# A change to a kernel

A Trainium2 kernel in raw Bass. Each change is traced through the code before it is run; then its result is given, and at the end why.

## The inputs

From the reference program:

~~~python
D_MODEL = 1024
BATCH = 1
SEQ = 256
DEPTH = 1
MEM_LEN = 256
N_BRANCH = 3
MIX_W = D_MODEL // 2
CONV_K = 3
SB_HEADS = 8
SB_HEAD_DIM = MIX_W // SB_HEADS
SB_BLOCK = 128
RET_HEADS = 4
RET_HEAD_DIM = MIX_W // RET_HEADS
RET_CHUNK = 128
XA_HEADS = 4
XA_HEAD_DIM = D_MODEL // XA_HEADS
D_FF = 4 * D_MODEL
ROPE_BASE = 10000.0
EPS = 1e-6
SPLIT_POINTS = tuple(MIX_W * i for i in range(1, 11))
IN_COLS = 10 * MIX_W + N_BRANCH * D_MODEL
DEPTH_2 = 2
N_A_LAYERS = DEPTH_2 // 2
N_B_LAYERS = DEPTH_2 - N_A_LAYERS
DN_ALPHA = (2 * DEPTH_2) ** 0.25
DN_BETA = (8 * DEPTH_2) ** -0.25
SSD_EXPAND = 2
SSD_D_INNER = SSD_EXPAND * D_MODEL
SSD_HEAD_DIM = 64
SSD_N_HEADS = SSD_D_INNER // SSD_HEAD_DIM
SSD_N_GROUPS = 8
SSD_HEADS_PER_GROUP = SSD_N_HEADS // SSD_N_GROUPS
SSD_D_STATE = 128
SSD_CONV = 4
SSD_CHUNK = 128
SSD_GN = SSD_N_GROUPS * SSD_D_STATE
SSD_CONV_DIM = SSD_D_INNER + 2 * SSD_GN
SSD_IN_DIM = 2 * SSD_D_INNER + 2 * SSD_GN + SSD_N_HEADS
SSD_DT_MIN = 0.001
def setup_inputs(seed=0):
    out = dict(first_inputs(seed))
    for name, value in second_inputs(seed + 1).items():
        if name != "x":
            out[name + "_2"] = value
    return out
def setup_inputs(seed=0):
    import zlib
    import numpy as np
    out = dict(_drawn_inputs(seed))
    spreads = {}
    factors = {'b_gate': 8.0,
     'conv_b': 5.17,
     'ret_norm_g': 8.0,
     'norm_xa_g': 8.0,
     'norm_mem_g': 8.0,
     'norm_mlp_g': 3.18,
     'ssd_conv_b_2': 5.761,
     'ssd_D_2': 3.034,
     'ssd_norm_g_2': 7.69,
     'kv_norm_g_2': 8.0,
     'q_norm_g_2': 8.0,
     'ffn_conv_b_2': 6.644}
    for name, (base, spread) in spreads.items():
        noise = np.random.default_rng([zlib.crc32(name.encode()), seed]).standard_normal(out[name].shape)
        drawn = base * np.exp(spread * noise) if base else spread * noise
        out[name] = __import__('jax').numpy.asarray(drawn.astype(out[name].dtype))
    for name, factor in factors.items():
        out[name] = (out[name] * factor).astype(out[name].dtype)
    return out
~~~

## The kernel

This version passes the check below. Parts that the changes do not touch are left out, as marked.

~~~python
import math
from contextlib import ExitStack
import concourse.bass as bass
import numpy as np
from concourse import mybir
F32 = mybir.dt.float32
F32R = mybir.dt.float32r
I32 = mybir.dt.int32
ALU = mybir.AluOpType
ACT = mybir.ActivationFunctionType
AX_X = mybir.AxisListType.X
P = 128
T = 256
NT = T // P
D = 1024
KD = D // P
MIX = D // 2
SB_HEADS, SB_DIM = 8, 64
RET_HEADS, RET_DIM = 4, 128
XA_HEADS, XA_DIM = 4, 256
D_FF = 4 * D
INNER = 2 * D
SSD_HEADS, SSD_P, SSD_GROUPS = 32, 64, 8
XBC = INNER + 2 * SSD_GROUPS * P
MLA_HEADS, NOPE, ROPE = 8, 128, 64
Q_RANK, KV_RANK = 384, 256
FFN = 2816
FFN_TILES = FFN // P
ALPHA = 4 ** 0.25
RMS_EPS, LN_EPS = 1e-6, 1e-5
TRI = 3 * P
SLOTS = 3
# ... lines 33 to 39 stand in the diff
    for h in range(SSD_HEADS):
        steps.append(("head", h))
        if h % 8 == 2 and h > 8:
            steps += [("none", 0), ("norm", h // 8 - 1)]
        if h % 8 == 3 and h > 8:
            steps += [("none", 0), ("yT", h // 8 - 1)]
    steps.append(("tail", SSD_HEADS))
# ... lines 47 to 53 stand in the diff
    c = np.zeros((P, C_END), np.float32)
# ... lines 55 to 63 stand in the diff
    a[:, A_M3:A_D3] = np.concatenate([strict, np.ones((P, P)), strict], 1)
    gamma = np.log1p(-np.exp2(-5.0 - np.arange(RET_HEADS)))
    for h in range(RET_HEADS):
        rel = np.arange(T)[None, :] - i[:, None]
        decay = np.where(rel >= 0, np.exp(np.maximum(rel, 0) * gamma[h]), 0.0) * RET_DIM ** -0.5
        a[:, A_D3 + h * TRI:A_D3 + (h + 1) * TRI] = np.concatenate([decay, decay[:, :P]], 1)
    half = RET_DIM // 2
    inv = np.float32(10000.0) ** (-np.arange(0, RET_DIM, 2, dtype=np.float32) / np.float32(RET_DIM))
    ang = (np.arange(T, dtype=np.float32)[:, None] * inv[None, :]).astype(np.float64).reshape(NT, P, half)
# ... lines 73 to 78 left out
class Plan:
# ... lines 80 to 82 left out
        self.use = {}
        self.turn, self.summed = 0, 0
    def unit(self, key, w, k0, kt, c0, n):
        assert key not in self.at, key
        self.at[key] = len(self.units)
        self.units.append((w.rearrange("(k p) n -> p k n", p=P)[:, k0:k0 + kt, c0:c0 + n], kt, n))
    def gemm(self, key, unit, bank=None):
        if bank is None:
            bank, self.turn = self.turn, (self.turn + 1) % 4
        assert key not in self.use, key
        self.use[key] = (bank, self.drains[bank], ("unit", self.at[unit]))
        self.drains[bank] += 1
    def small(self, key, bank):
        assert key not in self.use, key
        self.use[key] = (bank, self.drains[bank], ("fill", self.fills[bank]))
        self.drains[bank] += 1
        self.fills[bank] += 1
    def named(self, key, bank, signal, value):
        assert key not in self.use, key
        self.use[key] = (bank, self.drains[bank], (signal, value))
        self.drains[bank] += 1
    def sums(self, name, last, banks):
# ... lines 105 to 118 left out
def plan(w):
# ... lines 120 to 122 left out
    SQ, SK, SV, RET, CB, CC, CH, GATE = (MIX * j for j in (3, 4, 5, 6, 0, 1, 2, 10))
# ... lines 124 to 314 left out
def build(nc, w, out):
    plan_ = plan(w)
    use, at, units = plan_.use, plan_.at, plan_.units
    ctx = ExitStack()
    with ctx:
        def sb(name, shape, dt=F32):
            return ctx.enter_context(nc.sbuf_tensor(name, shape, dt))
        def sem(name):
            return ctx.enter_context(nc.semaphore(name))
        raw = [sb(f"raw{i}", [P, UNIT]) for i in range(SLOTS)]
        whi = [sb(f"whi{i}", [P, UNIT], F32R) for i in range(SLOTS)]
        wlo = [sb(f"wlo{i}", [P, UNIT], F32R) for i in range(SLOTS)]
# ... lines 327 to 333 stand in the diff
        rows = sb("rows", [P, 4, D])
        xn = sb("xn", [P, NT, D])
        bn = sb("bn", [P, 8, 2, 6])
        mv = sb("mv", [P, 8, 2])
        msq, ms, rstd, mhalf = (sb(n, [P, 8]) for n in ("msq", "ms", "rstd", "mhalf"))
        nmx, rsum, rinv = (sb(n, [P, 2, 2]) for n in ("nmx", "rsum", "rinv"))
        ang, turns = sb("ang", [P, NT, 32]), sb("turns", [P, NT, 32])
# ... lines 341 to 350 stand in the diff
            n = int(np.prod(shape))
            assert off + n <= ARENA, (off, n)
            v = arena[:, off:off + n]
# ... lines 354 to 360 stand in the diff
        sqT, skT, svN = room(3200, 4, T), room(4224, 4, T), room(5248, NT, MIX)
        rN = [room(6272 + 1024 * r, NT, MIX) for r in range(4)]
        uT = room(10368, 4, T + 2)
        ccT = [room(11400 + 512 * b, 2, T) for b in range(2)]
        S0 = 12424
# ... lines 366 to 369 left out
        rqT, rkT, ropet = room(S0, 4, T), room(S0 + 1024, 4, T), room(S0 + 2048, 2, MIX)
# ... lines 371 to 386 left out
        bcT, xsN, szN = room(0, 16, T), room(4096, NT, INNER), room(8192, NT, INNER)
# ... lines 388 to 391 left out
        dec = [room(14336 + TRI * b, TRI) for b in range(3)] + [crow[:, :]]
# ... lines 393 to 400 left out
        bank = [ctx.enter_context(nc.psum_tensor(f"bank{i}", [P, 512], F32)) for i in range(8)]
        landed = [sem(f"landed{i}") for i in range(SLOTS)]
        hi_split, lo_split = sem("hi_split"), sem("lo_split")
        unit_used = sem("unit_used")
        bank_summed = sem("bank_summed")
        filled = [sem(f"filled{i}") for i in range(8)]
        drained = [sem(f"drained{i}") for i in range(8)]
        x_in = [sem(f"x_in{t}") for t in range(NT)]
        ident_in = sem("ident_in")
        cst_in, cst_a_in, pv_in = sem("cst_in"), sem("cst_a_in"), sem("pv_in")
        mem_in, small_in, pos_in = sem("mem_in"), sem("small_in"), sem("pos_in")
        row_in = [sem(f"row_in{s}") for s in range(4)]
        act_step, dve_step = sem("act_step"), sem("dve_step")
        pool_step = sem("pool_step")
        x_hi = sem("x_hi")
# ... lines 416 to 428 stand in the diff
        def view(buf, kt, n):
            return buf[:, 0:kt * n].rearrange("p (k n) -> p k n", k=kt)
        def wait_bank(eng, key):
            b, _, (kind, n) = use[key]
            if kind == "unit":
                eng.wait_ge(unit_used, n + 1)
            elif kind == "fill":
                eng.wait_ge(filled[b], n + 1)
            else:
                eng.wait_ge({"sb_av": sb_av, "ssd_y": ssd_y, "m_o": m_o, "bank_summed": bank_summed}[kind], n)
            return bank[b]
# ... lines 440 to 450 stand in the diff
        mlp0 = plan_.mlp["unit"]
        @block.sync
        def _(sp):
            x_tiles = w["x"][0].rearrange("(t p) n -> p t n", p=P)
            sp.dma_start(xn[:, 0, :], x_tiles[:, 0, :]).then_inc(x_in[0], 16)
# ... lines 456 to 491 left out
        def _(pool):
            def row(slot, vector, n=D):
# ... lines 494 to 520 left out
            pool.dma_start(cst[:, C_TRI:], w["constants"][:, C_TRI:]).then_inc(cst_in, 16)
# ... lines 522 to 567 left out
        def _(act):
            A = nc.scalar.activation
            steps, parts, nxt = [0], [0], [0]
            def mark(ins):
                ins.then_inc(act_step, 1)
                steps[0] += 1
            def chain(ins):
                mark(ins)
                act.wait_ge(act_step, steps[0])
            def split(u, rounds=0):
# ... lines 578 to 581 left out
                A(whi[u % SLOTS][:, 0:kt * n], raw[u % SLOTS][:, 0:kt * n], ACT.Copy).then_inc(hi_split, 1)
# ... lines 583 to 586 left out
            def part(dst, src):
                A(dst, src, ACT.Copy).then_inc(x_hi, 1)
                parts[0] += 1
            def part_bank(dst, key, n=2):
                part(dst, pair(wait_bank(act, key), n))
            def copy_bank(dst, key, src):
                b = wait_bank(act, key)
                A(dst, src(b), ACT.Copy).then_inc(drained[use[key][0]], 1)
# ... lines 595 to 598 left out
            act.dma_start(ident, w["constants"][:, C_IDENT:C_TRI]).then_inc(ident_in, 16)
# ... lines 600 to 602 left out
            for name, dst in (("sq", sqT), ("sk", skT)):
                for j in range(2):
                    hi()
                    copy_bank(dst[:, 2 * j:2 * j + 2, :], (name, j), pair)
                    if (name, j) == ("sk", 1):
# ... lines 608 to 617 stand in the diff
            nc.scalar.preload_act_table_set("natural_log_exp_and_others")
            hi()
            for t in range(NT):
                copy_bank(svN[:, t, :], ("sv", t), lambda b: b[:, :])
            for k in range(14):
                hi()
                if k < SB_HEADS:
# ... lines 625 to 628 left out
                    A(t_, t_, ACT.Ln, bias=1.0).then_inc(sb_ln, 1)
                if 1 <= k <= SB_HEADS:
                    wait_drained(act, ("bet", k - 1))
                    a = sb_a[(k - 1) % 2]
                    A(a, a, ACT.Exp).then_inc(sb_exp, 1)
# ... lines 634 to 648 left out
            for n in range(3):
                for hf in range(2):
                    for g in range(3):
# ... lines 652 to 656 left out
                        if g < 2:
# ... lines 658 to 663 left out
                            A(sig[g][:, 1, :], b[:, T:2 * T], ACT.Sigmoid, bias=pv[:, col + 1:col + 2])\
                                .then_inc(drained[use[("gate", n, hf, g)][0]], 1)
                        if step == 2:
                            A(rgs, rN[3], ACT.Sigmoid).then_inc(rg_sig, 1)
# ... lines 668 to 692 left out
            for k in range(XA_HEADS + 3):
# ... lines 694 to 696 left out
                if 1 <= k <= XA_HEADS:
# ... lines 698 to 700 left out
                    for t in range(NT):
                        e = A(xp[i % 2][:, t, :], b[:, T * t:T * t + T], ACT.Exp, bias=nmx[:, i % 2, t:t + 1],
                              scale=XA_DIM ** -0.5, accum_out=rsum[:, i % 2, t:t + 1])
                    e.then_inc(drained[use[("xs", i)][0]], 1)
# ... lines 705 to 711 left out
            def mlp_group(g, i=0):
# ... lines 713 to 715 left out
                A(up_r[g % 3], pair(b), ACT.Relu).then_inc(drained[g % 3], 1)
                act.wait_ge(drained[g % 3], i + use[key][1] + 1)
                A(up_s[g % 3], up_r[g % 3], ACT.Square).then_inc(up_sq, 1)
                act.wait_ge(up_sq, i * 3 + g + 1)
                A(r_hi[:, 2 * (g % 3):2 * (g % 3) + 2, :], up_s[g % 3], ACT.Copy).then_inc(x_hi, 1)
# ... lines 721 to 740 left out
            def ssd_silu(m):
                dst = bcT[:, 2 * m:2 * m + 2, :] if m < 8 else sxT[m % 2]
                act.wait_ge(s_conv, m + 1)
                A(dst, scv[m % 2], ACT.Silu).then_inc(s_silu, 1)
            def xs_copy(j):
                copy_bank(xsN[:, :, 256 * j:256 * j + 256], ("xsN", j), pair)
            for m in range(16):
# ... lines 748 to 755 left out
                for ct in range(2):
                    A(scv[m % 2][:, ct, :], b[:, T * ct:T * ct + T], ACT.Identity, scale=pv[:, 96 + tile + ct:97 + tile + ct],
                      bias=pv[:, 520 + tile + ct:521 + tile + ct])
                A(spad[m % 2][:, :, 3:3 + T], pair(b), ACT.Copy).then_inc(drained[use[key][0]], 1)
                if m == 0:
                    wait_drained(act, "dt")
                    chain(A(dtv[:, :, :], dtb[:, :, :], ACT.Abs))
                    chain(A(dtv[:, :, :], dtv[:, :, :], ACT.Exp, scale=-1.0))
                    A(dtv[:, :, :], dtv[:, :, :], ACT.Ln, bias=1.0).then_inc(dt_log, 1)
                    act.wait_ge(small_in, 96)
# ... lines 766 to 772 stand in the diff
            xs_copy(6)
            nc.scalar.preload_act_table_set("exp_and_others")
            for u in range(SSD_UNITS):
# ... lines 776 to 794 stand in the diff
                            tile = 4 * (h % 2) + 2 * j
                            if h >= 2:
                                act.wait_ge(unit_used, at[("so", h - 2, 1)] + 1)
                            part_bank(r_hi[:, tile:tile + 2, :], ("yT", h, j))
                if u == 0:
                    xs_copy(7)
            def ffn_first(layer, g, x, i=0):
# ... lines 802 to 807 left out
                for ct in range(2):
                    tile = FFN_TILES * x + 2 * g + ct
                    wcol, bcol = 128 + 132 * layer + 88 + tile, 392 + 44 * layer + tile
                    A(fcv[p_][x][:, ct, :], b[:, T * ct:T * ct + T], ACT.Identity, scale=pv[:, bass.ds(i * 4 + wcol, 1)],
                      bias=pv[:, bass.ds(i * 4 + bcol, 1)])
                A(fpad[p_][x][:, :, 2:2 + T], pair(b), ACT.Copy).then_inc(drained[use[key][0]], 1)
            def ffn_silu(layer, g, i=0):
                act.wait_ge(f_conv, i * 4 + 22 * layer + 2 * g + 1)
                A(fcv[g % 2][0], fcv[g % 2][0], ACT.Silu).then_inc(f_silu, 1)
            def ffn_part(layer, g, i=0):
                act.wait_ge(f_prod, i * 2 + 11 * layer + g + 1)
                A(r_hi[:, 2 * (g % 2):2 * (g % 2) + 2, :], fcv[g % 2][0], ACT.Copy).then_inc(x_hi, 1)
# ... lines 820 to 904 left out
        def _(dve):
            V = nc.vector
            steps, parts, nxt, powers = [0], [0], [0], [0]
            def mark(ins):
                ins.then_inc(dve_step, 1)
                steps[0] += 1
            def chain(ins):
                mark(ins)
                dve.wait_ge(dve_step, steps[0])
# ... lines 914 to 923 left out
            def part(dst_lo, src, dst_hi):
                parts[0] += 1
                dve.wait_ge(x_hi, parts[0])
                return V.tensor_tensor(dst_lo, src, dst_hi.bitcast(F32), ALU.subtract)
            def part_bank(lo_, hi_, key, tiles):
                b = wait_bank(dve, key)
                part(lo_[:, tiles, :], pair(b), hi_[:, tiles, :]).then_inc(drained[use[key][0]], 1)
# ... lines 931 to 933 left out
            def done(key):
                return drained[use[key][0]]
# ... lines 936 to 940 left out
            def inverse(n, eps, rms, first=0):
                dve.wait_ge(dve_step, steps[0])
                c = slice(first, first + n)
                if rms:
                    chain(V.tensor_tensor(msq[:, c], mv[:, c, 0], mv[:, c, 0], ALU.mult))
                    V.scalar_tensor_tensor(ms[:, c], msq[:, c], eps, mv[:, c, 1], ALU.add, ALU.add).then_inc(ms_ready, 1)
                else:
                    V.tensor_scalar(ms[:, c], mv[:, c, 1], eps, None, ALU.add).then_inc(ms_ready, 1)
                powers[0] += 1
                return powers[0]
# ... lines 951 to 991 left out
            def layer_norm(name, gain, bias, alpha=ALPHA):
                def scale(t):
# ... lines 994 to 1035 left out
            for k in range(14):
# ... lines 1037 to 1074 left out
                if k in (10, 11):
                    x_ = rN[k - 10]
                    for t in range(NT):
# ... lines 1078 to 1089 left out
                        dve.wait_ge(dve_step, steps[0])
                        V.tensor_tensor(x_[:, t, :], ropet[:, 0, :], ropet[:, 1, :], ALU.add).then_inc(q_rot, 1)
                if k in (12, 13):
                    j = k - 12
                    b = wait_bank(dve, ("cb", j))
                    V.tensor_tensor(ccT[j], ccT[j], pair(b), ALU.mult).then_inc(done(("cb", j)), 1)
                    part(r_lo[:, 2 * j:2 * j + 2, :], ccT[j], r_hi[:, 2 * j:2 * j + 2, :]).then_inc(conv_lo, 1)
            step = 0
            for n in range(3):
                for hf in range(2):
                    for g in range(3):
                        lo()
                        head = step - 2
                        if 0 <= head < RET_HEADS:
                            b = wait_bank(dve, ("rs", head))
                            V.tensor_tensor(rsT[head % 2], b[:, 0:TRI], ca[:, A_D3 + TRI * head:A_D3 + TRI * (head + 1)], ALU.mult)\
                                .then_inc(done(("rs", head)), 1)
                        if step == 6:
# ... lines 1108 to 1111 left out
                            dve.wait_ge(dve_step, steps[0])
# ... lines 1113 to 1115 left out
                        if step == 7:
                            wait_inverse(ret_inverse)
                            for t in range(NT):
# ... lines 1119 to 1122 left out
                                ins.then_inc(done(("ro", t)), 1)
# ... lines 1124 to 1130 left out
                        if step == 9:
                            dve.wait_ge(dve_step, steps[0])
# ... lines 1133 to 1137 left out
                        if g == 2:
                            for j in range(2):
# ... lines 1140 to 1146 left out
                                V.tensor_tensor(m if n == 0 else scaled[j], pair(b), sig[j], ALU.mult).then_inc(done(key), 1)
# ... lines 1148 to 1150 left out
                                if n == 2:
                                    V.tensor_tensor(m, m, scaled[j], ALU.add).then_inc(merged_done, 1)
# ... lines 1153 to 1217 left out
                lo()
            parts[0] += MLP_GROUPS
            residual(lambda c, t: ("mlp", c, t), RMS_EPS, True)
            rms_out(xn, xn, 0, 2)
            xT_parts("h4", h_lo, h_hi)
# ... lines 1223 to 1229 stand in the diff
                key = ("bc", m) if m < 8 else ("xc", m - 8)
# ... lines 1231 to 1249 stand in the diff
                        y = scv[m % 2][:, ct, :]
                        ins = V.scalar_tensor_tensor(y, spad[m % 2][:, ct, tap:tap + T], pv[:, 32 * tap + tile + ct:32 * tap + tile + ct + 1],
                                                     y, ALU.mult, ALU.add)
                        if tap:
                            mark(ins)
                    if tap:
                        dve.wait_ge(dve_step, steps[0])
                ins.then_inc(s_conv, 1)
                if m == 0:
                    b = wait_bank(dve, "dt")
                    V.tensor_tensor(dtb[:, :, :], b[:, 0:2 * SSD_HEADS].rearrange("p (t h) -> p t h", t=NT),
                                    row_dt[:, :].unsqueeze(1).to_broadcast([P, NT, SSD_HEADS]), ALU.add).then_inc(done("dt"), 1)
# ... lines 1262 to 1266 left out
            def prepare(q):
# ... lines 1268 to 1276 left out
                dve.wait_ge(dve_step, steps[0])
                for t in range(NT):
                    x3 = xsN[:, t, cols].rearrange("p (h d) -> p h d", d=SSD_P)
                    V.tensor_tensor(x3, x3, dtv[:, t, hs].unsqueeze(2).to_broadcast([P, 8, SSD_P]), ALU.mult).then_inc(xdt_ready, 1)
            def add_sums(q):
                for t in range(NT):
                    y = yN[q % 2][:, t, :]
                    b = wait_bank(dve, ("y", q, t))
                    V.tensor_tensor(y, y, b[:, :], ALU.add).then_inc(done(("y", q, t)), 1)
            def gate(q):
                for t in range(NT):
                    y = yN[q % 2][:, t, :]
                    wait_drained(dve, ("y", q, t))
                    wait_drained(dve, ("zz", q, t))
                    mark(V.tensor_tensor(y, y, szN[:, t, MIX * q:MIX * q + MIX], ALU.mult))
            def group_stats(q):
                dve.wait_ge(dve_step, steps[0])
                groups = [(2 * t + g, yN[q % 2][:, t, 256 * g:256 * g + 256]) for t in range(NT) for g in range(2)]
                for i, y in groups:
                    mark(V.bn_stats(bn[:, i, 0, :], y))
# ... lines 1297 to 1303 stand in the diff
                gains = rows[:, 2:4, :].rearrange("p s n -> p (s n)")
                for t in range(NT):
                    for g in range(2):
                        y = yN[q % 2][:, t, 256 * g:256 * g + 256]
                        V.scalar_tensor_tensor(y, y, rstd[:, 2 * t + g:2 * t + g + 1], gains[:, MIX * q + 256 * g:MIX * q + 256 * g + 256],
                                               ALU.mult, ALU.mult).then_inc(y_done, 1)
            dve.wait_ge(s_conv, 16)
            prepare(0)
            for u in range(SSD_UNITS):
# ... lines 1313 to 1326 stand in the diff
                            group_inverse = group_stats(q - 1)
                        if h % 8 == 5 and q < 3:
                            prepare(q + 1)
                    if what == "norm":
                        group_norm(h, group_inverse)
# ... lines 1332 to 1340 left out
            def ffn_taps(layer, g, x, i=0):
                key = ("fu", layer, g, x)
                dve.wait_ge(done(key), i + use[key][1] + 1)
                for tap in (1, 0):
                    for ct in range(2):
# ... lines 1346 to 1348 left out
                        ins = V.scalar_tensor_tensor(y, fpad[g % 2][x][:, ct, tap:tap + T], pv[:, bass.ds(i * 4 + wcol, 1)], y, ALU.mult, ALU.add)
# ... lines 1350 to 1390 left out
            def ffn_pads():
                for b in range(2):
                    for x in range(2):
                        V.memset(fpad[b][x][:, :, 0:2], 0.0).then_inc(dve_step, 1)
                        steps[0] += 1
                dve.wait_ge(dve_step, steps[0])
# ... lines 1397 to 1415 left out
            part(r_lo[:, 2, :], bank[use[("latq", 1)][0]][:, 0:T], r_hi[:, 2, :]).then_inc(done(("latq", 1)), 1)
# ... lines 1417 to 1420 left out
            def rotate(dst1, dst2, x1, x2, cos, sin, tmps):
                for o, a, b in zip(tmps, (x1, x2, x2, x1), (cos, sin, cos, sin)):
                    mark(V.tensor_tensor(o, a, b, ALU.mult))
                dve.wait_ge(dve_step, steps[0])
# ... lines 1425 to 1430 left out
            dve.wait_ge(dve_step, steps[0])
# ... lines 1432 to 1449 left out
            scale = (NOPE + ROPE) ** -0.5
            blocks = (slice(0, P), slice(P, TRI))
            for k in range(MLA_HEADS + 3):
                if k < MLA_HEADS:
                    b = wait_bank(dve, ("ms", k))
                    V.scalar_tensor_tensor(mss[k % 2], b[:, 0:TRI], scale, mask3, ALU.mult, ALU.add).then_inc(done(("ms", k)), 1)
# ... lines 1456 to 1477 left out
        def _(pe):
            M = nc.tensor.matmul
# ... lines 1480 to 1485 left out
            def fill(key):
                return filled[use[key][0]]
# ... lines 1488 to 1606 left out
            for n in range(3):
                for hf in range(2):
                    for g in range(3):
                        if step == 1:
                            pe.wait_ge(q_rot, 4)
                            for j in range(4):
# ... lines 1613 to 1617 left out
                                last.then_inc(fill(("rT", j)), 1)
# ... lines 1619 to 1622 left out
                        if 0 <= head < RET_HEADS:
                            b = claim(("rs", head))
                            M(b[:, 0:T], rkT[:, head, 0:P], rqT[:, head, :], start=True, stop=True)
                            M(b[:, T:TRI], rkT[:, head, P:T], rqT[:, head, P:T], start=True, stop=True).then_inc(fill(("rs", head)), 1)
                        if 1 <= head <= RET_HEADS:
# ... lines 1628 to 1637 left out
                            if i == RET_HEADS - 1:
                                o0.then_inc(fill(("ro", 0)), 1)
                                o1.then_inc(fill(("ro", 1)), 1)
                        if step == 11:
                            pe.wait_ge(ret_out, 2)
                            for j in range(2):
# ... lines 1644 to 1648 left out
                                last.then_inc(fill(("retT", j)), 1)
# ... lines 1650 to 1679 left out
            for k in range(XA_HEADS + 3):
                if k < XA_HEADS:
                    b_unit(at[("xq", k)], r_hi, r_lo, one(("xq", k)), ready=None if k else xT_ready("h2"))
                if 1 <= k <= XA_HEADS:
# ... lines 1684 to 1690 left out
                    last.then_inc(fill(("xs", i)), 1)
                if 2 <= k <= XA_HEADS + 1:
# ... lines 1693 to 1698 left out
                    last.then_inc(fill(("xp", i)), 1)
                if k >= 3:
# ... lines 1701 to 1711 left out
                    last.then_inc(fill(("xo", i)), 1)
# ... lines 1713 to 1718 left out
            def mlp_up(g, i=0):
                b, n, _ = use[("up", g)]
                def out_(j):
                    if n or not isinstance(i, int):
                        pe.wait_ge(drained[b], i + n)
# ... lines 1724 to 1741 left out
            for j in range(8):
# ... lines 1743 to 1751 left out
                if j == 4:
                    pe.wait_ge(dta_ready, 2)
                    pe.wait_ge(cst_in, 16)
                    b = claim("cum")
                    for t in range(NT):
                        last = M(b[:, SSD_HEADS * t:SSD_HEADS * (t + 1)], tri, dta[:, t, :], start=True, stop=True)
                    last.then_inc(fill("cum"), 1)
                if j == 6:
# ... lines 1760 to 1766 stand in the diff
                b = claim(("xsN", j))
                for t in range(NT):
                    for ct in range(2):
                        last = nc.tensor.transpose(b[:, T * t + P * ct:T * t + P * ct + P], sxT[j % 2][:, ct, P * t:P * t + P], ident)
                last.then_inc(fill(("xsN", j)), 1)
            for j in range(8):
# ... lines 1773 to 1794 stand in the diff
                    y_banks[:] = [claim(("y", h // 8, t)) for t in range(NT)]
                s = dec[h % 4]
                M(y_banks[0][:, cs], s[:, 0:P], xsN[:, 0, xs], start=True, stop=True)
                M(y_banks[1][:, cs], s[:, P:T], xsN[:, 0, xs], start=True, stop=False)
                M(y_banks[1][:, cs], s[:, T:TRI], xsN[:, 1, xs], start=False, stop=True).then_inc(ssd_y, 1)
            def ssd_step(n):
# ... lines 1801 to 1808 left out
                if what == "yT":
                    pe.wait_ge(y_done, 4 * h + 4)
                    for j in range(2):
# ... lines 1812 to 1816 left out
                        last.then_inc(fill(("yT", h, j)), 1)
# ... lines 1818 to 1833 left out
            def ffn(layer, name):
                transpose_x(name, xn)
                banks = [[claim(("ffn", layer, c, t)) for t in range(NT)] for c in range(2)]
                def up(g, i=0):
                    for x in range(2):
                        b, n, _ = use[("fu", layer, g, x)]
                        def out_(j):
                            if n or not isinstance(i, int):
                                pe.wait_ge(drained[b], i + n)
# ... lines 1843 to 1864 left out
            def latents(name, sources):
                for j in range(2):
# ... lines 1867 to 1870 left out
                    last.then_inc(fill((name, j)), 1)
# ... lines 1872 to 1875 left out
            def qr_transpose(a):
# ... lines 1877 to 1880 left out
                last.then_inc(fill(("qrT", a)), 1)
# ... lines 1882 to 1906 left out
            for k in range(MLA_HEADS + 3):
                if k < MLA_HEADS:
# ... lines 1909 to 1917 left out
                    M(b[:, P:TRI], qrT[r, k // 2, P:T], krT[r, :], start=False, stop=True).then_inc(fill(("ms", k)), 1)
                if 2 <= k <= MLA_HEADS + 1:
# ... lines 1920 to 1924 left out
                    last.then_inc(fill(("mp", i)), 1)
# ... lines 1926 to 1959 left out
~~~

## The check

Each version is built for the chip and then run in the instruction-level simulator with its race detector on. The run must end, and the outputs must be finite and agree with the reference within bounds. A version can fail by a data race, a semaphore race, a deadlock, NaN or inf, wrong values, a read of memory that it has not written, or a refusal by the build. The simulator fills memory that was never written with NaN and refuses most reads of bytes that still belong to an earlier tile.

## Change 1, to the kernel above

~~~diff
--- before.py
+++ after.py
@@ -33,7 +33,6 @@
 UNIT = 2048
 MLP_GROUPS = D_FF // 256
 FFN_GROUPS = FFN // 256
-BIG = -(2.0 ** 100)
 SSD_UNITS, SSD_PER_UNIT = 16, 4
 def ssd_steps():
     steps = [("none", 0)] * SSD_PER_UNIT
@@ -47,7 +46,7 @@
     steps += [("none", 0)] * (SSD_PER_UNIT * (SSD_UNITS - 2) - 1 - len(steps)) + [("yT", 3)]
     return steps + [("none", 0)] * (SSD_PER_UNIT * 2)
 SSD_STEPS = ssd_steps()
-C_IDENT, C_TRI, C_MASK, C_BIG, C_INVF, C_END = 0, 128, 256, 640, 1024, 1056
+C_IDENT, C_TRI, C_MASK, C_KEEP, C_INVF, C_END = 0, 128, 256, 640, 1024, 1056
 A_M3, A_D3, A_COS, A_SIN, A_NEGU, A_NEG1, A_END = 0, 384, 1920, 2176, 2432, 2560, 2688
 def constants():
     i = np.arange(P)
@@ -55,9 +54,9 @@
     c[:, C_IDENT:C_TRI] = np.eye(P)
     c[:, C_TRI:C_MASK] = i[:, None] <= i[None, :]
     hide = np.where(i[None, :] <= i[:, None], 0.0, -3e38)
-    c[:, C_MASK:C_BIG] = np.concatenate([hide, np.zeros((P, P)), hide], 1)
-    big = np.where(i[:, None] <= i[None, :], 0.0, BIG)
-    c[:, C_BIG:C_INVF] = np.concatenate([big, np.zeros((P, P)), big], 1)
+    c[:, C_MASK:C_KEEP] = np.concatenate([hide, np.zeros((P, P)), hide], 1)
+    keep = i[:, None] <= i[None, :]
+    c[:, C_KEEP:C_INVF] = np.concatenate([keep, np.ones((P, P)), keep], 1)
     c[:, C_INVF:] = np.float32(1) / np.float32(10000.0) ** (np.arange(0, ROPE, 2, dtype=np.float32) / np.float32(ROPE))
     a = np.zeros((P, A_END), np.float32)
     strict = (i[:, None] < i[None, :]).astype(np.float32)
@@ -327,7 +326,7 @@
         h_hi, h_lo = sb("h_hi", [P, KD, T], F32R), sb("h_lo", [P, KD, T], F32R)
         r_hi, r_lo = sb("r_hi", [P, KD, T], F32R), sb("r_lo", [P, KD, T], F32R)
         cst = sb("cst", [P, C_END])
-        identr, bigr = sb("identr", [P, P], F32R), sb("bigr", [P, TRI], F32R)
+        pick = sb("pick", [2 * SSD_HEADS, SSD_HEADS], F32R)
         pv = sb("pv", [P, 5 * P])
         row_dt, row_alog, row_d = sb("row_dt", [P, SSD_HEADS]), sb("row_alog", [P, SSD_HEADS]), sb("row_d", [P, SSD_HEADS])
         row_kv, row_q = sb("row_kv", [P, KV_RANK]), sb("row_q", [P, Q_RANK])
@@ -341,10 +340,11 @@
         pos_i, pos_f = sb("pos_i", [P, NT], I32), sb("pos_f", [P, NT])
         cosm, sinm = sb("cosm", [P, NT, 32]), sb("sinm", [P, NT, 32])
         dtv, dta, dtb = (sb(n, [P, NT, SSD_HEADS]) for n in ("dtv", "dta", "dtb"))
-        negcum = sb("negcum", [P, NT, SSD_HEADS])
+        negcum = sb("negcum", [P, NT, 2, SSD_HEADS])
         expa = sb("expa", [P, SSD_HEADS])
         crow = sb("crow", [P, TRI])
-        crow_hi, crow_lo = sb("crow_hi", [P, TRI], F32R), sb("crow_lo", [P, TRI], F32R)
+        crow2 = sb("crow2", [2 * SSD_HEADS, TRI], F32R)
+        cbm = [sb(f"cbm{b}", [P, TRI]) for b in range(2)]
         ARENA = 15500
         arena = sb("arena", [P, ARENA])
         def room(off, *shape):
@@ -354,7 +354,8 @@
             if len(shape) == 2:
                 v = v.rearrange("p (a b) -> p a b", a=shape[0])
             return v
-        ident, tri, mask3, invf = cst[:, C_IDENT:C_TRI], cst[:, C_TRI:C_MASK], cst[:, C_MASK:C_BIG], cst[:, C_INVF:C_END]
+        ident, tri, mask3, invf = cst[:, C_IDENT:C_TRI], cst[:, C_TRI:C_MASK], cst[:, C_MASK:C_KEEP], cst[:, C_INVF:C_END]
+        keep3 = cst[:, C_KEEP:C_INVF]
         ca = room(0, A_END)
         m3, negu, neg1 = ca[:, A_M3:A_D3], ca[:, A_NEGU:A_NEG1], ca[:, A_NEG1:A_END]
         row_ret = room(2688, MIX)
@@ -416,13 +417,14 @@
         conv_lo, merged_lo, up_lo, f_lo, f_tap = (sem(n) for n in ("conv_lo", "merged_lo", "up_lo", "f_lo", "f_tap"))
         ms_ready, rstd_ready = sem("ms_ready"), sem("rstd_ready")
         normed = sem("normed")
-        cst_r = sem("cst_r")
+        pick_ready = sem("pick_ready")
         sb_ln, sb_l_ready, sb_exp, sb_a_ready, sb_av = (sem(n) for n in ("sb_ln", "sb_l_ready", "sb_exp", "sb_a_ready", "sb_av"))
         q_rot, rg_sig, ret_out, merged_done = (sem(n) for n in ("q_rot", "rg_sig", "ret_out", "merged_done"))
         xa_max, xa_p, up_sq = sem("xa_max"), sem("xa_p"), sem("up_sq")
         f_conv, f_silu, f_prod = (sem(n) for n in ("f_conv", "f_silu", "f_prod"))
         dt_log, dta_ready, cum_row = sem("dt_log"), sem("dta_ready"), sem("cum_row")
         s_conv, s_silu, xdt_ready, s_w, ssd_y, y_done = (sem(n) for n in ("s_conv", "s_silu", "xdt_ready", "s_w", "ssd_y", "y_done"))
+        z_tanh = sem("z_tanh")
         lat_ready, q_roped, m_max, m_exp, m_p, m_o = (sem(n) for n in ("lat_ready", "q_roped", "m_max", "m_exp", "m_p", "m_o"))
         sin_arg, sin_done, stored = (sem(n) for n in ("sin_arg", "sin_done", "stored"))
         block = ctx.enter_context(nc.Block())
@@ -440,11 +442,6 @@
         def wait_drained(eng, key):
             b, n, _ = use[key]
             eng.wait_ge(drained[b], n + 1)
-        def wait_w(eng, h):
-            if h % 4 == 3:
-                wait_drained(eng, ("CB", h // 4))
-            else:
-                eng.wait_ge(s_w, 3 * (h // 4) + h % 4 + 1)
         def pair(b, n=2):
             return b[:, 0:n * T].rearrange("p (a t) -> p a t", a=n)
         n_units = len(units)
@@ -608,10 +605,6 @@
                         copy_bank(pv[:, 0:3 * P], "pv0", lambda b: b[:, 0:3 * P])
                         copy_bank(pv[:, 3 * P:3 * P + 168], "pv1", lambda b: b[:, 0:168])
             hi()
-            act.wait_ge(cst_in, 16)
-            act.wait_ge(ident_in, 16)
-            A(identr[:, :], ident, ACT.Copy).then_inc(cst_r, 1)
-            A(bigr[:, :], cst[:, C_BIG:C_INVF], ACT.Copy).then_inc(cst_r, 1)
             act.wait_ge(sin_arg, 2)
             A(sinm[:, :, :], sinm[:, :, :], ACT.Sin).then_inc(sin_done, 1)
             A(cosm[:, :, :], cosm[:, :, :], ACT.Sin).then_inc(sin_done, 1)
@@ -766,7 +759,7 @@
                     A(expa[:, :], row_alog[:, :], ACT.Exp).then_inc(dt_log, 1)
                 if m == 7:
                     act.wait_ge(cum_row, 1)
-                    part(crow_hi[:, :], crow[:, :])
+                    part(crow2[:, :], crow[0:2 * SSD_HEADS, :])
                 if m >= 10:
                     xs_copy(m - 10)
             ssd_silu(15)
@@ -776,19 +769,17 @@
                 for n, (what, h) in enumerate(SSD_STEPS[SSD_PER_UNIT * u:SSD_PER_UNIT * (u + 1)]):
                     if n == 1:
                         if u in (2, 4, 6, 8):
-                            nc.scalar.preload_act_table_set("silu_and_others")
                             for t in range(NT):
                                 key, c = ("zz", u // 2 - 1, t), MIX * (u // 2 - 1)
                                 b = wait_bank(act, key)
-                                A(szN[:, t, c:c + MIX], b[:, :], ACT.Silu).then_inc(drained[use[key][0]], 1)
-                            nc.scalar.preload_act_table_set("exp_and_others")
+                                A(szN[:, t, c:c + MIX], b[:, :], ACT.Tanh, scale=0.5).then_inc(z_tanh, 1)
                         hi()
                     if what == "head":
                         b = wait_bank(act, ("row", h))
                         if h >= 4:
                             act.wait_ge(ssd_y, h - 3)
-                        A(dec[h % 4][:, 0:T], b[:, 0:T], ACT.Exp, bias=negcum[:, 0, h:h + 1])
-                        A(dec[h % 4][:, T:TRI], b[:, T:TRI], ACT.Exp, bias=negcum[:, 1, h:h + 1])\
+                        A(dec[h % 4][:, 0:T], b[:, 0:T], ACT.Exp, bias=negcum[:, 0, 0, h:h + 1])
+                        A(dec[h % 4][:, T:TRI], b[:, T:TRI], ACT.Exp, bias=negcum[:, 1, 0, h:h + 1])\
                             .then_inc(drained[use[("row", h)][0]], 1)
                     if what == "yT":
                         for j in range(2):
@@ -1223,7 +1214,10 @@
             lo()
             for b in range(2):
                 mark(V.memset(spad[b][:, :, 0:3], 0.0))
-            chain(V.memset(crow[:, :], 0.0))
+            H = SSD_HEADS
+            dve.wait_ge(ident_in, 16)
+            V.tensor_tensor(pick[:, :], ident[0:2 * H, 0:H], ident[0:2 * H, H:2 * H], ALU.add).then_inc(pick_ready, 1)
+            dve.wait_ge(dve_step, steps[0])
             lo()
             for m in range(16):
                 lo()
@@ -1231,19 +1225,21 @@
                 tile = 16 + 2 * m if m < 8 else 2 * (m - 8)
                 if m == 5:
                     b = wait_bank(dve, "cum")
-                    V.tensor_scalar(negcum[:, :, :], b[:, 0:2 * SSD_HEADS].rearrange("p (t h) -> p t h", t=NT), -1.0, None, ALU.mult)\
+                    sums = b[:, 0:2 * SSD_HEADS].rearrange("p (t h) -> p t h", t=NT)
+                    V.tensor_scalar(negcum[:, :, :, :], sums.unsqueeze(2).to_broadcast([P, NT, 2, SSD_HEADS]), -1.0, None, ALU.mult)\
                         .then_inc(done("cum"), 1)
                 if m == 7:
                     b = wait_bank(dve, "cumT")
-                    H = SSD_HEADS
-                    mark(V.tensor_scalar(crow[0:H, 0:P], b[0:H, 0:P], -1.0, None, ALU.mult))
-                    V.tensor_scalar(crow[0:H, 2 * P:TRI], b[0:H, P:2 * P], -1.0, None, ALU.mult).then_inc(done("cumT"), 1)
+                    H2 = 2 * SSD_HEADS
+                    mark(V.tensor_scalar(crow[0:H2, 0:P], b[0:H2, 0:P], -1.0, None, ALU.mult))
+                    V.tensor_scalar(crow[0:H2, 2 * P:TRI], b[0:H2, P:2 * P], -1.0, None, ALU.mult).then_inc(done("cumT"), 1)
                     dve.wait_ge(dve_step, steps[0])
                     wait_drained(dve, "cumT")
-                    V.tensor_scalar(crow[0:H, P:2 * P], crow[0:H, 2 * P:TRI], crow[0:H, P - 1:P], None, ALU.add).then_inc(cum_row, 1)
+                    V.tensor_scalar(crow[0:H2, P:2 * P], crow[0:H2, 2 * P:TRI], crow[0:H2, P - 1:P], None, ALU.add).then_inc(cum_row, 1)
                 if m == 8:
                     dve.wait_ge(cum_row, 1)
-                    part(crow_lo[:, :], crow[:, :], crow_hi[:, :]).then_inc(cum_row, 1)
+                    low = slice(SSD_HEADS, 2 * SSD_HEADS)
+                    part(crow2[low, :], crow[low, :], crow2[low, :]).then_inc(cum_row, 1)
                 wait_drained(dve, key)
                 for tap in (2, 1, 0):
                     for ct in range(2):
@@ -1297,7 +1293,7 @@
                 dve.wait_ge(dve_step, steps[0])
                 for i, y in groups:
                     mark(V.bn_aggr(mv[:, i, :], bn[:, i, 0:1, :]))
-                return inverse(4, LN_EPS, True)
+                return inverse(4, 4 * LN_EPS, True)
             def group_norm(q, k):
                 dve.wait_ge(row_in[2], 32)
                 wait_inverse(k)
@@ -1313,14 +1309,23 @@
                 for n, (what, h) in enumerate(SSD_STEPS[SSD_PER_UNIT * u:SSD_PER_UNIT * (u + 1)]):
                     if n == 3 and u < SSD_UNITS - 1:
                         lo()
+                    if n == 2 and u in (2, 4, 6, 8):
+                        for t in range(NT):
+                            key, c = ("zz", u // 2 - 1, t), MIX * (u // 2 - 1)
+                            dve.wait_ge(z_tanh, u - 2 + t + 1)
+                            s = szN[:, t, c:c + MIX]
+                            V.scalar_tensor_tensor(s, s, 1.0, bank[use[key][0]][:, :], ALU.add, ALU.mult).then_inc(done(key), 1)
                     q = h // 8
                     if what == "head":
                         if h > 8 and h % 8 == 1:
                             add_sums(q - 1)
+                        m_ = cbm[(h // 4) % 2]
+                        if h % 4 == 0:
+                            b = wait_bank(dve, ("CB", h // 4))
+                            V.tensor_tensor(m_[:, :], b[:, 0:TRI], keep3, ALU.mult).then_inc(done(("CB", h // 4)), 1)
                         wait_drained(dve, ("row", h))
-                        b = wait_bank(dve, ("CB", h // 4))
-                        V.tensor_tensor(dec[h % 4], dec[h % 4], b[:, 0:TRI], ALU.mult)\
-                            .then_inc(done(("CB", h // 4)) if h % 4 == 3 else s_w, 1)
+                        wait_drained(dve, ("CB", h // 4))
+                        V.scalar_tensor_tensor(dec[h % 4], dec[h % 4], 1.0, m_[:, :], ALU.min, ALU.mult).then_inc(s_w, 1)
                         if h > 8 and h % 8 == 1:
                             gate(q - 1)
                         if h > 8 and h % 8 == 2:
@@ -1760,7 +1765,7 @@
                     wait_drained(pe, "cum")
                     b = claim("cumT")
                     for t in range(NT):
-                        last = nc.tensor.transpose(b[0:SSD_HEADS, P * t:P * t + P], negcum[:, t, :], ident)
+                        last = nc.tensor.transpose(b[0:2 * SSD_HEADS, P * t:P * t + P], negcum[:, t, :, :].rearrange("p a h -> p (a h)"), ident)
                     last.then_inc(fill("cumT"), 1)
             def xs_transpose(j):
                 pe.wait_ge(s_silu, 9 + j)
@@ -1773,22 +1778,20 @@
                 b_unit(at[("xc", j)], h_hi, h_lo, one(("xc", j)))
                 if j >= 1:
                     xs_transpose(j - 1)
-            pe.wait_ge(cst_r, 2)
+            pe.wait_ge(pick_ready, 1)
             pe.wait_ge(cum_row, 2)
             y_banks, so_banks = [], []
             def ssd_row(h):
                 b = claim(("row", h))
-                pick = identr[:, h:h + 1].to_broadcast([P, P])
-                M(b[:, 0:TRI], pick, crow_hi[:, :], start=True, stop=False)
-                M(b[:, 0:TRI], pick, crow_lo[:, :], start=False, stop=False)
-                M(b[:, 0:TRI], identr[:, :], bigr[:, :], start=False, stop=True).then_inc(fill(("row", h)), 1)
+                M(b[:, 0:TRI], pick[:, h:h + 1].to_broadcast([2 * SSD_HEADS, P]), crow2[:, :], start=True, stop=True)\
+                    .then_inc(fill(("row", h)), 1)
                 if h % 4 == 0:
                     g = h // 4
                     b = claim(("CB", g))
                     M(b[:, 0:T], bcT[:, g, 0:P], bcT[:, 8 + g, :], start=True, stop=True)
                     M(b[:, T:TRI], bcT[:, g, P:T], bcT[:, 8 + g, P:T], start=True, stop=True).then_inc(fill(("CB", g)), 1)
             def ssd_y_of(h):
-                wait_w(pe, h)
+                pe.wait_ge(s_w, h + 1)
                 cs, xs = slice(SSD_P * (h % 8), SSD_P * (h % 8) + SSD_P), slice(SSD_P * h, SSD_P * h + SSD_P)
                 if h % 8 == 0:
                     pe.wait_ge(xdt_ready, 2 * (h // 8) + 2)
~~~

### Trace

1. The hunks, in order.
   - `BIG` goes and `C_BIG` becomes `C_KEEP`, holding 0/1 in the same 384 columns.
   - `identr`, `bigr`, `crow_hi` and `crow_lo` go. `pick` [64,32] F32R, `crow2` [64,384] F32R and two `cbm` [128,384] arrive. `negcum` gains a dim of 2.
   - `cst_r` becomes `pick_ready`, and `z_tanh` is new. `wait_w` is gone.
   - ACT: two constant copies with waits on `cst_in` and `ident_in` go. The `crow` part covers 64 rows. Silu of zz becomes Tanh(z/2) with `z_tanh`. The Exp bias is indexed by copy 0.
   - DVE: `pick` replaces the `crow` memset. `negcum` is doubled, the low half of `crow2` is made in place, eps is times 4, a (tanh+1)*z step appears, and CB is masked once per four heads, followed by min/mult.
   - PE: a 64-column transpose, one row matmul per head, and a wait on `s_w >= h+1`.

2. Space. Per partition, removed: 512 + 1536 + 1536 + 1536 = 5120 bytes. Added: 128 (`pick`) + 256 (`negcum`) + 1536 (`crow2`) + 3072 (`cbm`) = 4992. The total shrinks by 128 bytes. One more semaphore is used. Most names are printed, and the hardware has 256.

3. `pick`. `ident[0:64,0:32] + ident[0:64,32:64]` gives pick[k,h] = 1 for k = h and for k = 32+h. Both inputs start at partition 0, so the quadrants agree. `dve.wait_ge(ident_in, 16)` orders the ident DMA. PE waits `pick_ready >= 1` before the first `ssd_row`.

4. `negcum`. `sums` is [128,2,32]; `unsqueeze(2)` broadcast gives [128,2,2,32], which matches the output: one PSUM input and three free dims. For each t the transpose input is 64 contiguous columns, with out `b[0:64, P*t:P*t+P]`. PE runs `wait_drained(pe, "cum")` first. Rows 0..31 and 32..63 both hold -cum. ACT's `negcum[:, t, 0, h:h+1]` is the same number as before.

5. `crow`. Is any row read without being written, now that the memset is gone? At m=7 DVE writes 0:64 over columns 0:128 and 256:384. It then waits `dve_step` and the cumT drain, and writes 128:256 from them. ACT waits `cum_row >= 1` and reads only 0:64, and DVE's low part reads 32:64. `crow` is also `dec[3]`, which ACT's two Exps write over all 128 rows and 384 columns before DVE reads it. Nothing unwritten is read.
   Can head 3's Exp overwrite `crow` too early? It needs row 3 from PE, and PE waited `cum_row >= 2`, raised by DVE's last read.

6. `crow2`. ACT writes hi into 64 rows with `x_hi`. DVE's `part` waits on `x_hi`, then computes crow - hi into rows 32:64 over its own input, element on element, both inputs starting at partition 32. The call counts on both sides stay at one, so `x_hi` numbering is unchanged. The matmul with K=64 sums hi[h] + lo[h], the same two products as the old pair. One `start=True, stop=True` group fills columns 0:384 of one bank, within 512.

7. `keep3`. The printed DVE code at its first read has no direct `cst_in` wait. At m=5, however, DVE waited for bank "cum", filled by a PE matmul issued after `pe.wait_ge(cst_in, 16)`. That chain orders the pool DMA before the DVE read. ACT's removed waits protected only its two removed copies, as far as printed lines show.

8. Masking arithmetic. In diagonal blocks with t < s the exponent cum[t] - cum[s] is now positive, where it used to be near -2^100. Can Exp reach inf? It needs a sum above about 88 over up to 127 steps of dt*exp(A_log). The draws of those inputs are left out, so the size is unknown. If it does reach inf, `ALU.min` with 1.0 returns 1, and times a masked 0 gives 0, so no NaN is made and the output stays finite. Only an intermediate `dec` value could be inf, which a strict check on the way would catch. This stays open. For t >= s the exponent is at most about 0, so min changes nothing beyond rounding.

9. `s_w`. It now rises by one per head, 32 in all. PE waits h+1: head 0 needs 1, head 17 needs 18, head 31 needs 32. One producer in queue order, so no ambiguity. The increment is on the instruction that writes `dec`.

10. `cbm`. At h=0 DVE writes `cbm[0]` and raises the CB drain. `wait_drained(dve, ("CB", 0))` precedes the read, which covers the same-engine read-after-write.
    Is reuse at h=8 safe against head 3's read? DVE had already waited for row 7's drain. ACT's head 7 waited `ssd_y >= 4`, and PE's y of head 3 waited `s_w >= 4`. That read had completed. Heads 16 and 24 follow the same pattern.
    The CB drain moves from the fourth head to the first. Each group still drains once, so `drained` counts hold and PE is released sooner.

11. zz. The ACT waits `wait_bank`, writes Tanh into `szN`, and raises `z_tanh`. DVE waits u-2+t+1: u=2 gives 1, 2; u=4 gives 3, 4; u=8 gives 7, 8, against eight increments. Only then does DVE read the bank, so the two engines' bank reads are ordered and PE cannot reclaim before `done(key)`. The Trainium skill lists tanh in `exp_and_others`, the set already loaded, so dropping the switches is sound.
    `gate(0)` runs at head 9, step 13, in u=3, after zz 0 at u=2. gate(1) is at about step 25 (u=6), after u=4. `wait_drained(("zz", q, t))` covers it.

12. Does the later zz drain close a cycle? DVE at n=2 waits for ACT's n=1, which does not wait on DVE's n=2 of that unit. A cycle would need PE to claim the zz bank before issuing rows for n=0 or n=1. The plan and the PE step body are left out, so only a small residual remains.

13. Scale. (tanh(z/2)+1)*z = 2*silu(z). The gated y doubles and its mean square is times 4. With `4 * LN_EPS` the rstd halves, so the result is equal to the old one. In the printed code the gated `yN` is read only by `group_stats` and `group_norm`.

14. Weighing. Every new operand is legal on the printed lines, and each new read has a wait. The riskiest accesses are `dec` with Exp of a positive exponent, bounded by `ALU.min`, and the later zz drain. The first could fail as a non-finite intermediate if inputs are large and the check looks there; the second could hang only through unseen lines. The forecast is a pass, with inf as the main alternative.

Verdict before the run: it passes the check (chance of passing: 69 in 100).

### Result

The version produced NaN or inf.

~~~text
NonfiniteError: dt.float32@bank0_set:[[512, 128], [1, 256]]_acted has 1247 nonfinite elements, 3.8055419921875%
~~~

## Trying a fix

Step 8 left this open. The message's 1247 nonfinite elements are an activation result over 256 columns of `bank0`, rows 512 apart: most likely the first Exp of a head, reading `b[:, 0:T]`. 1247 of 128 x 256 is its 3.8055%; `ALU.min` on DVE comes later. The exponent must be clamped before Exp.

~~~diff
--- before.py
+++ after.py
@@ -426,4 +426,5 @@
         s_conv, s_silu, xdt_ready, s_w, ssd_y, y_done = (sem(n) for n in ("s_conv", "s_silu", "xdt_ready", "s_w", "ssd_y", "y_done"))
         z_tanh = sem("z_tanh")
+        clamped = sem("clamped")
         lat_ready, q_roped, m_max, m_exp, m_p, m_o = (sem(n) for n in ("lat_ready", "q_roped", "m_max", "m_exp", "m_p", "m_o"))
         sin_arg, sin_done, stored = (sem(n) for n in ("sin_arg", "sin_done", "stored"))
@@ -779,6 +780,8 @@
                         if h >= 4:
                             act.wait_ge(ssd_y, h - 3)
-                        A(dec[h % 4][:, 0:T], b[:, 0:T], ACT.Exp, bias=negcum[:, 0, 0, h:h + 1])
-                        A(dec[h % 4][:, T:TRI], b[:, T:TRI], ACT.Exp, bias=negcum[:, 1, 0, h:h + 1])\
+                        A(dec[h % 4][:, 0:T], b[:, 0:T], ACT.Relu, bias=negcum[:, 0, 0, h:h + 1]).then_inc(clamped, 1)
+                        A(dec[h % 4][:, T:TRI], b[:, T:TRI], ACT.Relu, bias=negcum[:, 1, 0, h:h + 1]).then_inc(clamped, 1)
+                        act.wait_ge(clamped, 2 * h + 2)
+                        A(dec[h % 4], dec[h % 4], ACT.Exp, scale=-1.0)\
                             .then_inc(drained[use[("row", h)][0]], 1)
                     if what == "yT":
@@ -1227,5 +1230,5 @@
                     b = wait_bank(dve, "cum")
                     sums = b[:, 0:2 * SSD_HEADS].rearrange("p (t h) -> p t h", t=NT)
-                    V.tensor_scalar(negcum[:, :, :, :], sums.unsqueeze(2).to_broadcast([P, NT, 2, SSD_HEADS]), -1.0, None, ALU.mult)\
+                    V.tensor_scalar(negcum[:, :, :, :], sums.unsqueeze(2).to_broadcast([P, NT, 2, SSD_HEADS]), 1.0, None, ALU.mult)\
                         .then_inc(done("cum"), 1)
                 if m == 7:
~~~

With `negcum` holding +cum and `crow` -cum, Relu gives max(cum[s]-cum[t], 0), so Exp with scale -1 stays at about 1 or below, and allowed entries keep their value. `clamped` orders both Relu writes before the in-place Exp, whose drain still releases the bank and DVE. Relu shares the exp table set. One semaphore is added, no SBUF. The remaining risks are an unprinted use of `negcum` and a fault hidden so far, such as the later zz drain. Chance of passing: 85 in 100.

The patched version passed the check.

The run confirms that clamping before Exp removes the nonfinite result, and neither the `negcum` sign flip nor the later zz drain failed the check. It does not name the head that overflowed, and the patched version was not run on a chip. That `bank0` holds a head's row rests on the plan, whose lines are left out. The patch cures the fault and keeps one row matmul per head. It costs a wait inside each head, and the row bank drains after Exp although Relu reads it last.

## Why change 1 failed

The rule that decides is the check's own: NaN or inf fails a version, and the message shows that an instruction's intermediate result counts, not only the outputs. An fp32 exponential passes the largest finite value above about 88.7, so the bound has to be on its argument.

Before the change the `bigr` matmul in `ssd_row` supplied that bound. It added `BIG` in PSUM to the elements with t < s, so ACT read them near -2^100 and Exp gave 0.

On a chip harm to the outputs is unlikely: `ALU.min` with 1.0 should turn inf into 1 and the 0 of `keep3` into 0. That was not run.

The trace in hindsight. Step 8 found the place and then let it go: "This stays open." The check was not hypothetical, since it names NaN or inf as a failure. Step 14 called the positive exponent "bounded by `ALU.min`", but the min runs on DVE after ACT's Exp has produced its result, so it bounds nothing there. The forecast was a pass with no bound on the exponent.

The printed code pointed the other way. On the masked elements `ALU.min` with 1.0 matters only if Exp gives inf, since a finite value times the 0 of `keep3` is 0 without it. The Abs, Exp, Ln chain for `dtv` looks like part of a softplus, which is about 0.69 at a zero argument. With `expa` near 1, 127 such steps already give about 88, and no printed line bounds either factor. Step 8 noted that the exponent "used to be near -2^100", but the forecast did not treat the loss of that protection as decisive.

The recounted numbers hold: 5120 and 4992 bytes, 32 `s_w` increments, and head 9 at step 13. The hang left over in step 12 did not occur: the patched version leaves the `z_tanh` waits and the zz drain as they were, and it passed.

To carry over. When an additive mask before an Exp becomes a clamp or multiply after it, bound the unmasked exponent. If it can pass about 88, the Exp result itself is inf and fails a check of intermediates, whatever the later min makes of it.
